# A change to a kernel

A Trainium2 kernel in Tile. Each change is traced through the code before it is run; then its result is given, and at the end why.

## The inputs

From the reference program:

~~~python
D_MODEL = 1024
BATCH = 1
SEQ = 2048
DEPTH = 2
N_MIXERS = 2
N_ATTN_LAYERS = (DEPTH + 1) // 2
N_POOL_LAYERS = DEPTH // 2
N_HEADS = 16
QK_NOPE_DIM = 64
QK_ROPE_DIM = 32
V_HEAD_DIM = 64
Q_LORA_RANK = 256
KV_LORA_RANK = 128
ROPE_THETA = 10000.0
Q_BLOCK = 128
POOL_WINDOWS = (2, 4, 8, 16)
N_POOL_GROUPS = 4
POOL_GROUP_DIM = D_MODEL // N_POOL_GROUPS
N_EXPERT_GROUPS = 8
EXPERTS_PER_GROUP = 8
N_EXPERTS = N_EXPERT_GROUPS * EXPERTS_PER_GROUP
TOP_K_IN_GROUP = 2
D_EXPERT = 256
EXPERT_BLOCK = 128
DEEPNORM_ALPHA = (2 * DEPTH) ** 0.25
DEEPNORM_BETA = (8 * DEPTH) ** -0.25
LN_EPS = 1e-5
RMS_EPS = 1e-6
kernel_name = 'mla_pool_hier_moe_deepnorm'
_drawn_inputs = setup_inputs
def setup_inputs(seed: int = 0) -> dict:
    key = jax.random.key(seed)
    ks = jax.random.split(key, 24)
    f32 = jnp.float32
    nrm = lambda k, shape, s: jax.random.normal(k, shape, f32) * s
    LAT = Q_LORA_RANK + KV_LORA_RANK + QK_ROPE_DIM
    return {
        'x': jax.random.normal(ks[0], (BATCH, SEQ, D_MODEL), f32),
        'positions': (jnp.arange(SEQ, dtype=jnp.int32)[None, :]
                      + jax.random.randint(ks[1], (BATCH, 1), 0, 4096, dtype=jnp.int32)),
        'ln_g': 1.0 + nrm(ks[2], (DEPTH, 2, D_MODEL), 0.02),
        'ln_b': nrm(ks[3], (DEPTH, 2, D_MODEL), 0.02),
        'mla_w_in': nrm(ks[4], (N_ATTN_LAYERS, D_MODEL, LAT), D_MODEL ** -0.5),
        'mla_q_norm': 1.0 + nrm(ks[5], (N_ATTN_LAYERS, Q_LORA_RANK), 0.02),
        'mla_w_uq': nrm(ks[6], (N_ATTN_LAYERS, Q_LORA_RANK, N_HEADS * (QK_NOPE_DIM + QK_ROPE_DIM)), Q_LORA_RANK ** -0.5),
        'mla_kv_norm': 1.0 + nrm(ks[7], (N_ATTN_LAYERS, KV_LORA_RANK), 0.02),
        'mla_w_ukv': nrm(ks[8], (N_ATTN_LAYERS, KV_LORA_RANK, N_HEADS * (QK_NOPE_DIM + V_HEAD_DIM)), KV_LORA_RANK ** -0.5),
        'mla_w_o': nrm(ks[9], (N_ATTN_LAYERS, N_HEADS * V_HEAD_DIM, D_MODEL), (N_HEADS * V_HEAD_DIM) ** -0.5 * DEEPNORM_BETA),
        'pool_w': nrm(ks[10], (N_POOL_LAYERS, N_POOL_GROUPS, POOL_GROUP_DIM, POOL_GROUP_DIM), POOL_GROUP_DIM ** -0.5 * DEEPNORM_BETA),
        'pool_b': nrm(ks[11], (N_POOL_LAYERS, D_MODEL), 0.02),
        'pool_scale': 1.0 + nrm(ks[12], (N_POOL_LAYERS, D_MODEL), 0.1),
        'moe_w_grp': nrm(ks[13], (DEPTH, D_MODEL, N_EXPERT_GROUPS), D_MODEL ** -0.5),
        'moe_b_grp': nrm(ks[14], (DEPTH, N_EXPERT_GROUPS), 0.01),
        'moe_w_exp': nrm(ks[15], (DEPTH, D_MODEL, N_EXPERTS), D_MODEL ** -0.5),
        'moe_b_exp': nrm(ks[16], (DEPTH, N_EXPERTS), 0.01),
        'moe_w1': nrm(ks[17], (DEPTH, N_EXPERTS, D_MODEL, D_EXPERT), D_MODEL ** -0.5),
        'moe_w3': nrm(ks[18], (DEPTH, N_EXPERTS, D_MODEL, D_EXPERT), D_MODEL ** -0.5),
        'moe_w2': nrm(ks[19], (DEPTH, N_EXPERTS, D_EXPERT, D_MODEL), D_EXPERT ** -0.5 * DEEPNORM_BETA),
    }
def setup_inputs(seed=0):
    import zlib
    import numpy as np
    out = dict(_drawn_inputs(seed))
    spreads = {}
    factors = {'mla_q_norm': 8.0,
     'mla_kv_norm': 8.0,
     'pool_b': 3.723,
     'moe_b_grp': 7.327,
     'moe_b_exp': 26.989}
    for name, (base, spread) in spreads.items():
        noise = np.random.default_rng([zlib.crc32(name.encode()), seed]).standard_normal(out[name].shape)
        drawn = base * np.exp(spread * noise) if base else spread * noise
        out[name] = __import__('jax').numpy.asarray(drawn.astype(out[name].dtype))
    for name, factor in factors.items():
        out[name] = (out[name] * factor).astype(out[name].dtype)
    return out
~~~

## The kernel

This version passes the check below. Parts that the changes do not touch are left out, as marked.

~~~python
import math
from contextlib import ExitStack
import numpy as np
import concourse.bass as bass
import concourse.tile as tile
from concourse import mybir
F32 = mybir.dt.float32
F32R = mybir.dt.float32r
BF16 = mybir.dt.bfloat16
I32 = mybir.dt.int32
U32 = mybir.dt.uint32
AF = mybir.ActivationFunctionType
ALU = mybir.AluOpType
AX = mybir.AxisListType
PSUM = bass.MemoryType.PSUM
DRAM = bass.MemoryType.DRAM
P = 128
S = 2048
D = 1024
NT = S // P
ND = D // P
# ... lines 22 to 27 stand in the diff
NWO = 5
LATE = -4
ROPE_AT = 0
MIX_AT = 44
LAST_AT = 64
NX = 4
NG = 8
NJ = 8
F = 256
NF = F // P
EMPTY = 1.0e6
H = 16
# ... lines 40 to 46 left out
TB = 512
# ... lines 48 to 56 left out
def make_consts(tc, pool):
    nc = tc.nc
    c = Consts()
    c.ident = pool.tile([P, P], F32, name="ident")
    nc.gpsimd.memset(c.ident, 1.0)
    nc.gpsimd.affine_select(c.ident, c.ident, pattern=[[-1, P]], compare_op=ALU.is_equal, fill=0.0,
                            base=0, channel_multiplier=1)
    c.ones = pool.tile([P, P], F32, name="ones")
    nc.gpsimd.memset(c.ones, 1.0)
    c.onesb = pool.tile([P, P], BF16, name="onesb")
    nc.gpsimd.memset(c.onesb, 1.0)
    c.trib = pool.tile([P, P], BF16, name="trib")
    nc.gpsimd.affine_select(c.trib, c.onesb, pattern=[[1, P]], compare_op=ALU.is_gt, fill=0.0,
                            base=0, channel_multiplier=-1)
    c.triinc = pool.tile([P, P], F32, name="triinc")
# ... lines 72 to 81 stand in the diff
    nc.vector.tensor_copy(c.iota, c.iotai)
    c.toki = pool.tile([P, NT], I32, name="toki")
# ... lines 84 to 89 stand in the diff
    active = []
    slot = min(starts)
    while active or any(k >= slot for k in starts):
        active += starts.pop(slot, [])
        for g in list(active):
            try:
                next(g)
# ... lines 97 to 102 left out
def split(nc, hi, lo, src, lo_engine=None):
    nc.scalar.copy(hi, src)
    (lo_engine or nc.vector).tensor_tensor(lo, src, hi.bitcast(F32), op=ALU.subtract)
# ... lines 106 to 165 left out
def projections(tc, c, I, QN, QR, K, KR, V, CS, after):
    nc = tc.nc
    with ExitStack() as ctx, ExitStack() as ctxa:
        pa = ctxa.enter_context(tc.tile_pool(name="pj0", bufs=2, reuse_waits="tile"))
        psa = ctxa.enter_context(tc.tile_pool(name="pj_ps0", bufs=2, space=PSUM, reuse_waits="tile"))
        p1 = ctx.enter_context(tc.tile_pool(name="pj1", bufs=1, side="right", reuse_waits="tile"))
        p2 = ctx.enter_context(tc.tile_pool(name="pj2", bufs=2, side="right", reuse_waits="tile"))
        ps = ctx.enter_context(tc.tile_pool(name="pj_ps", bufs=2, side="right", space=PSUM, reuse_waits="tile"))
        xr = {}
        def load_x(t):
            xr[t] = pa.tile([P, ND, 256], F32, name="xr")
            for j in range(2 if t == 0 else 1):
                sl = slice(j * P, (j + 1) * P) if t == 0 else slice(0, 256)
# ... lines 179 to 181 left out
            return [pool.tile(shape, F32R, name=nm + s, bufs=1) for s in "HL"]
# ... lines 183 to 201 left out
        def latents(t):
# ... lines 203 to 205 left out
            yield from wait_stages(4)
# ... lines 207 to 209 left out
            for h in range(2):
                hs = slice(4 * h, 4 * h + 4)
# ... lines 212 to 238 left out
            pc = psa.tile([P, 4, P], F32, name="pc")
# ... lines 240 to 243 left out
            sl = slice(tt * P, (tt + 1) * P)
# ... lines 245 to 251 left out
        def proj(b, col, w, ks, c0):
            cH, cL, kr = cc[b]
            pt = ps.tile([P, TB], F32, name="pt", bufs=4)
# ... lines 255 to 279 left out
        def key(b, tb, i):
            pt = proj(b, i, wkv, 1, 2)
            yield
            store(pt, K[2 * i:2 * i + 2, :, tb].rearrange("h d t -> (h d) t"), nc.vector.tensor_copy if i % 2 and b < NB - 1 else nc.scalar.copy)
        def query(b, tb, i):
            pt = proj(b, i, wuq, 2, 0)
            yield
            store(pt, QN[2 * i:2 * i + 2, :, tb].rearrange("h d t -> (h d) t"), nc.scalar.copy)
        def query_rope(b, tb, i):
            pt = proj(b, H // 2 + i, wuq, 2, 0)
# ... lines 290 to 293 left out
        def value(b, tb, tt):
            cH, cL, kr = cc[b]
            v = p2.tile([P, H * DV], F32, name="v")
            sl = slice(tt * P, (tt + 1) * P)
            pvs = []
            for j in range(2):
                pv = ps.tile([P, TB], F32, name="pt", bufs=4)
# ... lines 301 to 328 left out
        base = 4 + 4 * 3 + 17
# ... lines 330 to 343 left out
class Router:
    def __init__(self, tc, c, pool, work, psum, psum1, w_grp, b_grp, w_exp, b_exp, tag):
        nc = tc.nc
        self.tc, self.nc, self.c = tc, nc, c
        self.work, self.psum = work, psum
        self.wr = pool.tile([P, ND, NG + NE], F32, name="wr")
        nc.sync.dma_start(self.wr[:, :, 0:NG], w_grp.rearrange("(k p) g -> p k g", p=P))
        nc.sync.dma_start(self.wr[:, :, NG:], w_exp.rearrange("(k p) g -> p k g", p=P))
        self.br = pool.tile([P, NG + NE], F32, name="br")
        nc.scalar.dma_start(self.br[:, 0:NG], b_grp.partition_broadcast(P))
        nc.scalar.dma_start(self.br[:, NG:], b_exp.partition_broadcast(P))
        self.ohsum = pool.tile([P, NE], BF16, name=f"ohsum{tag}")
        nc.gpsimd.memset(self.ohsum, 0.0)
        self.exp_ = pool.tile([P, NT, 2], F32, name=f"rexp{tag}")
        self.pos = pool.tile([P, NT, 2], F32, name=f"rpos{tag}")
# ... lines 359 to 372 stand in the diff
        gi = w.tile([P, 8], U32, name="gi", bufs=4)
        nc.vector.max_index(gi, gm, lg[:, 0:NG])
        gf = w.tile([P, 1], F32, name="gf", bufs=4)
        nc.vector.tensor_copy(gf, gi[:, 0:1])
        goh = w.tile([P, NG], F32, name="goh", bufs=4)
        nc.vector.tensor_scalar(goh, c.iota[:, 0:NG], gf, None, op0=ALU.is_equal)
        ngm = w.tile([P, 1], F32, name="ngm", bufs=4)
        nc.vector.tensor_scalar(ngm, gm[:, 0:1], -1.0, None, op0=ALU.mult)
        ge = w.tile([P, NG], F32, name="ge", bufs=4)
# ... lines 382 to 388 stand in the diff
        nc.vector.tensor_reduce(es, tmp, axis=AX.X, op=ALU.add)
        em = w.tile([P, 8], F32, name="em", bufs=4)
        nc.vector.max(em, es)
        ei = w.tile([P, 8], U32, name="ei", bufs=4)
        nc.vector.max_index(ei, em, es)
        ef = w.tile([P, 2], F32, name="ef", bufs=4)
        nc.vector.tensor_copy(ef, ei[:, 0:2])
        g8 = w.tile([P, 1], F32, name="g8", bufs=4)
        nc.vector.tensor_scalar(g8, gf, float(NJ), None, op0=ALU.mult)
# ... lines 398 to 401 left out
        nc.vector.tensor_scalar(nem, em[:, 0:1], -1.0, None, op0=ALU.mult)
        pe = w.tile([P, 2], F32, name="pe", bufs=4)
        ps = w.tile([P, 1], F32, name="ps", bufs=4)
        nc.scalar.activation(pe, em[:, 0:2], AF.Exp, bias=nem, accum_out=ps)
# ... lines 406 to 409 left out
        nc.vector.tensor_scalar(self.val[:, t, :, 1], pe, rden, None, op0=ALU.mult)
        yield
        oh = w.tile([P, 2, NE], BF16, name="oh", bufs=4)
        for k in range(2):
            nc.vector.tensor_scalar(oh[:, k, :], c.iota[:, 0:NE], ex[:, k:k + 1], None, op0=ALU.is_equal)
        both = w.tile([P, NE], BF16, name="ohb", bufs=4)
        nc.vector.tensor_tensor(both, oh[:, 0, :], oh[:, 1, :], op=ALU.add)
        pr = self.psum.tile([P, NE], F32, name="plog")
# ... lines 418 to 425 stand in the diff
        for k in range(2):
            ohp = w.tile([P, P], F32, name="ohp", bufs=2)
            nc.vector.tensor_scalar(ohp, c.iota, self.pos[:, t, k:k + 1], None, op0=ALU.is_equal)
# ... lines 429 to 471 stand in the diff
        self.tc, self.nc, self.c = tc, tc.nc, c
        self.QN, self.QR, self.K, self.KR, self.V, self.M, self.R, self.OT = QN, QR, K, KR, V, M, R, OT
        self.kt, self.vs, self.qs, self.live = {}, {}, {}, {}
        self.ready, self.loaded = set(), set()
        self.order = [(hp, b) for hp in range(H // 2) for b in range(NB)]
        self.ctx = ExitStack()
        self.maxima_of_all = self.all_maxima()
    def pool(self, name, bufs, **kw):
        return self.ctx.enter_context(self.tc.tile_pool(name=name, bufs=bufs, reuse_waits="tile", **kw))
    def begin(self):
# ... lines 482 to 484 left out
        self.psm = self.pool("at_psm", 2, space=PSUM)
        self.maskb = p0.tile([P, P], F32, name="maskb")
        nc.gpsimd.memset(self.maskb, 0.0)
        nc.gpsimd.affine_select(self.maskb, self.maskb, pattern=[[-1, P]], compare_op=ALU.is_ge, fill=-1.0e30,
                                base=0, channel_multiplier=1)
        self.maskt = p0.tile([P, P], F32, name="maskt")
        nc.gpsimd.memset(self.maskt, 0.0)
        nc.gpsimd.affine_select(self.maskt, self.maskt, pattern=[[1, P]], compare_op=ALU.is_ge, fill=-1.0e30,
                                base=0, channel_multiplier=-1)
# ... lines 494 to 530 left out
    def maxima(self, hp, b):
# ... lines 532 to 551 left out
        nc.vector.tensor_reduce(mc, mx, axis=AX.X, op=ALU.max)
        yield
        yield
        pt = self.psm.tile([P, TB], F32, name="pm", bufs=2)
# ... lines 556 to 624 left out
            self.live[hp, b] = self.pso.tile([P, TB], F32, name="po", bufs=2), pe
        po, acc = self.live[hp, b]
        last = k == 4 * b + 3
# ... lines 628 to 691 left out
    def __init__(self, tc, pool, work, g, b, tag, queue=None):
        nc = tc.nc
        self.nc, self.work = nc, work
# ... lines 695 to 706 left out
def transposed(nc, c, ps, work, x, out):
    xT = work.tile([P, ND, P], F32, name="rxT")
    out.append(xT)
    for half in range(2):
        pt = ps.tile([P, 4, P], F32, name="rpt", bufs=2)
# ... lines 712 to 716 left out
class OutWeights:
# ... lines 718 to 722 left out
        return [pool.tile([P, D], F32R, name=f"wo{s}{k}") for s in "HL"]
    def fill(self, k, raw):
        self.nc.sync.dma_start(raw, self.w_o[k * P:(k + 1) * P, :])
        split(self.nc, *self.parts[k], raw)
def output_projection(tc, c, I, wo, OT, X1, rt_pool, prefetch):
    nc = tc.nc
    with ExitStack() as ctx:
        p1 = ctx.enter_context(tc.tile_pool(name="op1", bufs=1, reuse_waits="tile"))
        ps = ctx.enter_context(tc.tile_pool(name="op_ps", bufs=2, space=PSUM, reuse_waits="tile"))
        ps1 = ctx.enter_context(tc.tile_pool(name="op_ps1", bufs=1, space=PSUM, reuse_waits="tile"))
        w = ctx.enter_context(tc.tile_pool(name="op2", bufs=2, reuse_waits="tile"))
        for k in range(NWO, ND):
            wo.parts.append(wo.pair(p1, k))
            wo.fill(k, w.tile([P, D], F32, name="z", bufs=4))
        rt = Router(tc, c, rt_pool, w, ps, ps1, I["w_grp"][0], I["b_grp"][0], I["w_exp"][0], I["b_exp"][0], "0")
        norm = Norm(tc, p1, w, I["ln_g"][0, 0], I["ln_b"][0, 0], "00")
        loads = []
        def token_tile(t):
            sl = slice(t * P, (t + 1) * P)
# ... lines 742 to 748 left out
            for half in range(2):
                pz = ps.tile([P, 512], F32, name="pz", bufs=3)
                hs = slice(half * 512, half * 512 + 512)
                n = 0
                for k in range(ND):
                    for a, b in ((0, 0), (1, 0), (0, 1)):
                        nc.tensor.matmul(pz, o[:, a, k, :], wo.parts[k][b][:, hs], start=(n == 0), stop=(n == 3 * ND - 1))
                        n += 1
                yield
                nc.vector.scalar_tensor_tensor(z[:, hs], z[:, hs], ALPHA, pz, op0=ALU.mult, op1=ALU.add,
                                               accum_out=total[:, half:half + 1])
            yield from norm(z, z, total)
            nc.scalar.dma_start(X1[sl, :], z)
            yield
            xT = []
            yield from transposed(nc, c, ps1, w, z, xT)
# ... lines 765 to 771 stand in the diff
def residual(nc, w, X, Y, sl, out, loads, x=None):
    t0 = sl.start
    ya = w.tile([P, D], F32, name="rya", bufs=6)
    nc.sync.dma_start(ya, Y[sl, :])
    yb = w.tile([P, D], F32, name="ryb")
    loads.append(nc.sync.dma_start(yb, Y[t0 + S:t0 + S + P, :]))
    if x is None:
        x = w.tile([P, D], F32, name="rx")
        nc.sync.dma_start(x, X[sl, :])
    yield
    nc.gpsimd.tensor_tensor(ya, ya, yb, op=ALU.add)
# ... lines 783 to 786 left out
class PoolMixer:
# ... lines 788 to 795 left out
    def build(self, row, square):
# ... lines 797 to 802 left out
        for g, win in enumerate((2, 4, 8, 16)):
            yield
            first, same, before = (b[:, g, :] for b in self.band)
            nc.gpsimd.affine_select(same, c.ones, pattern=[[1, P]], compare_op=ALU.is_ge, fill=0.0,
                                    base=0, channel_multiplier=-1)
            nc.gpsimd.affine_select(same, same, pattern=[[-1, P]], compare_op=ALU.is_gt, fill=0.0,
                                    base=win, channel_multiplier=1)
            cnt = square()
# ... lines 811 to 816 left out
            nc.gpsimd.affine_select(before, before, pattern=[[-1, P]], compare_op=ALU.is_gt, fill=0.0,
                                    base=win - P, channel_multiplier=1)
# ... lines 819 to 838 left out
def pool_layer(tc, c, I, mixer, X1, Y, X3, rt_pool, prefetch):
    nc = tc.nc
    with ExitStack() as ctx:
        p1 = ctx.enter_context(tc.tile_pool(name="pl1", bufs=1, reuse_waits="tile"))
        ps = ctx.enter_context(tc.tile_pool(name="pl_ps", bufs=2, space=PSUM, reuse_waits="tile"))
        ps1 = ctx.enter_context(tc.tile_pool(name="pl_ps1", bufs=1, space=PSUM, reuse_waits="tile"))
        w = ctx.enter_context(tc.tile_pool(name="pl2", bufs=2, reuse_waits="tile"))
        band, pw, ag, cpair, csel = mixer.band, mixer.pw, mixer.ag, mixer.cpair, mixer.csel
        x2s, loads = {}, []
        n2 = rt = None
        def token_tile(t):
            sl = slice(t * P, (t + 1) * P)
# ... lines 851 to 859 left out
            for half in range(2):
                pt = ps1.tile([P, 4, P], F32, name="rpt", bufs=2)
# ... lines 862 to 872 left out
            for half in range(2):
                hs = slice(half * 512, half * 512 + 512)
# ... lines 875 to 881 left out
                nc.vector.scalar_tensor_tensor(r[:, hs], pz.rearrange("p a b -> p (a b)"), 1.0, r[:, hs],
                                               op0=ALU.mult, op1=ALU.add, accum_out=total[:, half:half + 1])
            x3 = w.tile([P, D], F32, name="x3")
            yield from n2(x3, r, total)
            nc.scalar.dma_start(X3[sl, :], x3)
            yield
            xT = []
            yield from transposed(nc, c, ps1, w, x3, xT)
            yield
            yield from rt.tile(t, lambda k: xT[0][:, k, :])
        def setup():
            nonlocal n2, rt
            with tc.issue_after(loads[-1].ins):
                n2 = Norm(tc, p1, w, I["ln_g"][1, 0], I["ln_b"][1, 0], "10")
            rt = Router(tc, c, rt_pool, w, ps, ps1, I["w_grp"][1], I["b_grp"][1], I["w_exp"][1], I["b_exp"][1], "1")
# ... lines 897 to 903 stand in the diff
class Moe:
    def __init__(self, tc, c, X, Y, w1, w3, w2, wpool, tag):
        self.tc, self.nc, self.c = tc, tc.nc, c
        self.X, self.Y = X, Y
        self.w1, self.w3, self.w2 = w1, w3, w2
        self.wpool, self.tag = wpool, tag
# ... lines 910 to 919 stand in the diff
        nc.sync.dma_start(w13[:, :, 1, :], self.w3[e].rearrange("(k p) f -> p k f", p=P))
        w2 = pool.tile([P, NF, D], F32, name="w2")
        self.loaded = nc.sync.dma_start(w2, self.w2[e].rearrange("(k p) d -> p k d", p=P))
        return w13, w2
    def gather(self, xg, idx):
        self.last["Pool"] = self.nc.gpsimd.indirect_dma_start(
            out=xg, out_offset=None, in_=self.X, in_offset=bass.IndirectOffsetOnAxis(ap=idx, axis=0),
            bounds_check=S - 1, oob_is_err=False)
        return xg
    def scatter(self, y, idx):
        st = self.nc.gpsimd.indirect_dma_start(
            out=self.Y, out_offset=bass.IndirectOffsetOnAxis(ap=idx, axis=0), in_=y, in_offset=None,
            bounds_check=2 * S - 1, oob_is_err=False)
# ... lines 933 to 944 stand in the diff
            pt = self.psum.tile([P, 4, P], F32, name="pt", bufs=2)
            for j in range(4):
                k = half * 4 + j
# ... lines 948 to 1045 stand in the diff
                for x in self.last.values():
                    behind.enter_context(self.tc.issue_after(x.ins))
                if i > until or i == NE:
                    next(aside, None)
                if i in FLEX_AT:
                    j = len(self.flex)
                    self.flex.append(self.table(self.bl[:, 0, j:j + 1], self.bl[:, 1, j:j + 1], j))
        self.xf = [self.gather(self.xg[(NP + j) % 3], self.flex[j][1]) for j in range(NFLEX)]
    def counts(self):
        nc, c, r, pool = self.nc, self.c, self.r, self.pool
# ... lines 1056 to 1072 stand in the diff
        nc.vector.tensor_scalar(cmp, thr, cnt[:, 0:1], None, op0=ALU.is_lt)
        ov = col("ov1")
        nc.vector.tensor_reduce(ov, cmp, axis=AX.X, op=ALU.add)
        pcum = self.psum.tile([P, 2, F], F32, name="ph", bufs=2)
        nc.tensor.matmul(pcum[:NE, 0, 0:1], c.triinc[:NE, :NE], ov, start=True, stop=True)
        cum = col("cum", 2)
        nc.vector.tensor_copy(cum[:, 1:2], pcum[:NE, 0, 0:1])
        nc.vector.tensor_tensor(cum[:, 0:1], cum[:, 1:2], ov, op=ALU.subtract)
        member, after = col("member", NE), col("after", NE)
        nc.vector.tensor_scalar(member, c.iota[:NE, 0:NE], cum[:, 0:1], None, op0=ALU.is_ge)
        nc.vector.tensor_scalar(after, c.iota[:NE, 0:NE], cum[:, 1:2], None, op0=ALU.is_ge)
        nc.vector.tensor_tensor(member, member, after, op=ALU.subtract)
# ... lines 1085 to 1091 stand in the diff
        nc.tensor.matmul(pb[:, 0, 0:2 * NE], c.ones[:NE, :], vals, start=True, stop=True)
        nc.tensor.matmul(pb[:, 0, 2 * NE:3 * NE], c.ones[:NE, :], member, start=True, stop=True)
        nc.tensor.matmul(pb[:, 0, 3 * NE:3 * NE + 1], c.ones[:NE, :], ov, start=True, stop=True)
        self.bl = pool.tile([P, 2, NE], F32, name="bl", bufs=1)
        bl = self.bl
        valid = pool.tile([P, NE], F32, name="valid", bufs=1)
        nc.vector.tensor_copy(valid, pb[:, 0, 2 * NE:3 * NE])
        nc.vector.tensor_tensor(bl[:, 0, :], pb[:, 0, 0:NE], valid, op=ALU.subtract)
        nc.vector.tensor_scalar(bl[:, 1, :], valid, float(-FAR), float(FAR), op0=ALU.mult, op1=ALU.add)
        nc.vector.tensor_tensor(bl[:, 1, :], bl[:, 1, :], pb[:, 0, NE:2 * NE], op=ALU.add)
        nc.vector.scalar_tensor_tensor(bl[:, 1, :], c.iota[:, 0:NE], float(P), bl[:, 1, :], op0=ALU.mult, op1=ALU.add)
        nb = pool.tile([1, 2], F32, name="nb", bufs=1)
        nc.vector.tensor_copy(nb[:, 0:1], pb[0:1, 0, 3 * NE:3 * NE + 1])
        nc.vector.tensor_scalar(nb[:, 1:2], nb[:, 0:1], float(-NFLEX), 0.0, op0=ALU.add, op1=ALU.max)
        self.total = pool.tile([1, 2], I32, name="total", bufs=1)
        nc.vector.tensor_copy(self.total, nb)
        self.ei = pool.tile([1, NFLEX], I32, name="ei", bufs=1)
# ... lines 1109 to 1111 left out
    def table(self, expert, first, tag):
        nc, c, r, pool = self.nc, self.c, self.r, self.pool
        sel = pool.tile([P, NT * 2], F32, name="sel", bufs=1)
        nc.vector.tensor_scalar(sel, r.exp_.rearrange("p t k -> p (t k)"), expert, None, op0=ALU.is_equal)
        vs = pool.tile([P, NT * 2, 2], F32, name="vs", bufs=1)
        nc.vector.tensor_tensor(vs, r.val.rearrange("p t k v -> p (t k) v"),
                                sel.unsqueeze(2).broadcast_to([P, NT * 2, 2]), op=ALU.mult)
        pr = pool.tile([P, NT * 2], F32, name="prl", bufs=1)
        nc.vector.tensor_scalar(pr, r.pos.rearrange("p t k -> p (t k)"), first, None, op0=ALU.subtract)
        pt = self.psum.tile([P, NF, P], F32, name="pt2", bufs=1)
        for i in range(NT * 2):
            oh = pool.tile([P, P], F32, name="ohv", bufs=2)
            nc.vector.tensor_scalar(oh, c.iota, pr[:, i:i + 1], None, op0=ALU.is_equal)
            nc.tensor.matmul(pt[:, 0, 0:2], oh, vs[:, i, :], start=(i == 0), stop=(i == NT * 2 - 1))
# ... lines 1126 to 1141 stand in the diff
            for j in range(NFLEX + 1):
                if j < NFLEX:
                    h = self.up(xT.pop(j), 0, w[j][0], self.flex[j][0])
                if j + 1 < NFLEX:
                    xT[j + 1] = self.new_xT()
                    self.turn(self.xf[j + 1], xT[j + 1])
                if j > 0:
                    self.scatter(self.down(hT.pop(j - 1), w[j - 1][1]), self.flex[j - 1][2])
                if j < NFLEX:
                    hT[j] = self.turn_h(h)
        n = nc.values_load(self.total[:, 1:2], min_val=0, max_val=NE, skip_runtime_bounds_check_because=why)
        with tc.For_i(0, n):
            self.scat = []
            joh = pool.tile([P, NE], F32, name="joh", bufs=1)
            nc.vector.tensor_scalar(joh, c.iota[:, 0:NE], self.jt, None, op0=ALU.is_equal)
            jm = pool.tile([P, 2, NE], F32, name="jm", bufs=1)
            nc.vector.tensor_tensor(jm, self.bl, joh.unsqueeze(1).broadcast_to([P, 2, NE]), op=ALU.mult)
            eb = pool.tile([P, 2], F32, name="eb", bufs=1)
            nc.vector.tensor_reduce(eb, jm, axis=AX.X, op=ALU.add)
# ... lines 1161 to 1167 stand in the diff
            self.scatter(self.down(self.turn_h(self.up(xT, 0, w13, g)), w2), idst)
def program(tc, I, out):
    nc = tc.nc
    with ExitStack() as ctx:
        dp = ctx.enter_context(tc.tile_pool(name="dram", bufs=1, space=DRAM))
        cp = ctx.enter_context(tc.tile_pool(name="consts", bufs=1, reuse_waits="tile"))
        X1 = dp.tile([S, D], F32, name="X1")
        X3 = dp.tile([S, D], F32, name="X3")
        Y = [dp.tile([2 * S, D], F32, name=f"Y{i}") for i in range(2)]
# ... lines 1177 to 1184 left out
        OT = dp.tile([2, H * DV, S], F32, name="OT")
        c = make_consts(tc, cp)
        rp = ctx.enter_context(tc.tile_pool(name="rt", bufs=1, reuse_waits="tile"))
# ... lines 1188 to 1190 left out
        wo = OutWeights(tc, I, wos.enter_context(tc.tile_pool(name="wo", bufs=1, side="right", reuse_waits="tile")))
# ... lines 1192 to 1194 left out
        def experts(i, rt, until, aside):
            with tc.tile_pool(name="mp", bufs=2, reuse_waits="tile") as mp, tc.tile_pool(name="mps", bufs=2, space=PSUM, reuse_waits="tile") as mps, ExitStack() as ex:
                extra = ex.enter_context(tc.tile_pool(name="wx", bufs=1, side="right", reuse_waits="tile"))
# ... lines 1198 to 1202 left out
        rt = output_projection(tc, c, I, wo, OT, X1, rp, moe[0].prefetch)
        wos.close()
        with ExitStack() as mix:
# ... lines 1206 to 1211 left out
            rt = pool_layer(tc, c, I, mixers[0], X1, Y[0], X3, rp, moe[1].prefetch)
        last, norms, xs = ctx.enter_context(ExitStack()), [], []
        def ending(row, square):
            pool = last.enter_context(tc.tile_pool(name="fin0", bufs=1, side="right", reuse_waits="tile"))
            with tc.issue_after(moe[1].loaded.ins):
                norms.append(Norm(tc, pool, None, I["ln_g"][1, 1], I["ln_b"][1, 1], "11", nc.sync))
                for t in range(NX):
                    xs.append(pool.tile([P, D], F32, name=f"fx{t}"))
# ... lines 1220 to 1222 left out
        with tc.tile_pool(name="fin2", bufs=6, reuse_waits="tile") as w:
            norm = norms[0]
            norm.work = w
            def token_tile(t):
                sl = slice(t * P, (t + 1) * P)
# ... lines 1228 to 1233 left out
def kernel(**inputs):
# ... lines 1235 to 1268 left out
    I = {k[3:-5]: nc.dram_tensor(k, v.shape, mybir.dt.from_np(v.dtype), kind="ExternalInput").ap()
# ... lines 1270 to 1275 left out
~~~

## The check

Each version is built for the chip and then run in the instruction-level simulator with its race detector on. The run must end, and the outputs must be finite and agree with the reference within bounds. A version can fail by a data race, a semaphore race, a deadlock, NaN or inf, wrong values, a read of memory that it has not written, or a refusal by the build. The simulator fills memory that was never written with NaN and refuses most reads of bytes that still belong to an earlier tile. Tile gives a tile its slot at its first write; tiles of one tag take their slots in the order in which the code first writes them, while other ready work may be reordered; a deadlock over slots is found when the kernel is built.

## Change 1, to the kernel above

~~~diff
--- before.py
+++ after.py
@@ -22,6 +22,10 @@
 NE = 64
 NP = NE // 2
 HP = P // 2
+HB = 32
+SL = P + HB
+ORDER_AT = 9
+FETCH_AT = 30
 NFLEX = 3
 FLEX_AT = (12, 24, 36)
 FAR = 8192
@@ -72,10 +76,11 @@
     nc.gpsimd.affine_select(c.triinc, c.ones, pattern=[[1, P]], compare_op=ALU.is_ge, fill=0.0,
                             base=0, channel_multiplier=-1)
     c.fold = pool.tile([P, P], F32, name="fold")
-    nc.gpsimd.affine_select(c.fold[:, 0:HP], c.ones[:, 0:HP], pattern=[[-1, HP]], compare_op=ALU.is_equal, fill=0.0,
+    nc.gpsimd.memset(c.fold[:, HB:HP], 0.0)
+    nc.gpsimd.affine_select(c.fold[:, 0:HB], c.ones[:, 0:HB], pattern=[[-1, HB]], compare_op=ALU.is_equal, fill=0.0,
                             base=0, channel_multiplier=1)
     nc.gpsimd.affine_select(c.fold[:, HP:], c.ones[:, HP:], pattern=[[1, HP]], compare_op=ALU.is_equal, fill=0.0,
-                            base=HP + 1 - P - HP, channel_multiplier=1)
+                            base=HP + 1 - SL, channel_multiplier=1)
     c.iotai = pool.tile([P, P], I32, name="iotai")
     nc.gpsimd.iota(c.iotai, pattern=[[1, P]], base=0, channel_multiplier=0)
     c.iota = pool.tile([P, P], F32, name="iota")
@@ -84,6 +89,12 @@
     nc.gpsimd.iota(c.toki, pattern=[[P, NT]], base=1, channel_multiplier=1)
     c.tok1 = pool.tile([P, NT], F32, name="tok1")
     nc.vector.tensor_copy(c.tok1, c.toki)
+    c.half = pool.tile([P, 2], F32, name="half")
+    nc.vector.tensor_scalar(c.half[:, 0:1], c.tok1[:, 0:1], HP + 0.5, None, op0=ALU.is_lt)
+    nc.vector.tensor_scalar(c.half[:, 1:2], c.tok1[:, 0:1], HP + 0.5, None, op0=ALU.is_gt)
+    c.row = pool.tile([P, 1], F32, name="row")
+    nc.vector.tensor_scalar(c.row, c.half[:, 1:2], float(-HP), -1.0, op0=ALU.mult, op1=ALU.add)
+    nc.vector.tensor_tensor(c.row, c.row, c.tok1[:, 0:1], op=ALU.add)
     return c
 def run_slots(starts):
     starts = {k: list(v) for k, v in starts.items()}
@@ -359,14 +370,17 @@
         self.val = pool.tile([P, NT, 2, 2], F32, name=f"rval{tag}")
         for k in range(2):
             nc.gpsimd.tensor_scalar(self.val[:, :, k, 0], c.tok1, 1.0, float(k * S), op0=ALU.mult, op1=ALU.add)
-        self.ptab = psum1.tile([P, 2, NE], F32, name="ptab")
+        self.ptab = psum1.tile([P, P], F32, name="ptab")
+        self.perm = pool.tile([P, 2, NE], F32, name=f"perm{tag}")
+        self.order = pool.tile([1, NE], I32, name=f"order{tag}")
+        self.arranged = False
     def tile(self, t, xT):
         nc, c, w = self.nc, self.c, self.work
         pl = self.psum.tile([P, NG + NE], F32, name="plog")
         for k in range(ND):
             nc.tensor.matmul(pl, xT(k), self.wr[:, k, :], start=(k == 0), stop=(k == ND - 1))
         yield
-        lg = w.tile([P, NG + NE], F32, name="lg", bufs=4)
+        lg = w.tile([P, NG + NE], F32, name="lg", bufs=3)
         nc.vector.tensor_tensor(lg, pl, self.br, op=ALU.add)
         gm = w.tile([P, 8], F32, name="gm", bufs=4)
         nc.vector.max(gm, lg[:, 0:NG])
@@ -382,7 +396,7 @@
         gs = w.tile([P, 1], F32, name="gs", bufs=4)
         nc.scalar.activation(ge, lg[:, 0:NG], AF.Exp, bias=ngm, accum_out=gs)
         yield
-        tmp = w.tile([P, NJ, NG], F32, name="esel", bufs=4)
+        tmp = w.tile([P, NJ, NG], F32, name="esel", bufs=3)
         nc.vector.tensor_tensor(tmp, lg[:, NG:].rearrange("p (g j) -> p j g", g=NG),
                                 goh.unsqueeze(1).broadcast_to([P, NJ, NG]), op=ALU.mult)
         es = w.tile([P, NJ], F32, name="es", bufs=4)
@@ -418,8 +432,11 @@
         nc.tensor.matmul(pr, c.onesb, self.ohsum, start=True, stop=False)
         nc.tensor.matmul(pr, c.trib, both, start=False, stop=True)
         nc.gpsimd.tensor_tensor(self.ohsum, self.ohsum, both, op=ALU.add)
-        yield
-        rk = w.tile([P, 2, NE], F32, name="rk", bufs=4)
+        if t == ORDER_AT:
+            twice = w.tile([P, 2, NE], BF16, name="oh", bufs=4)
+            nc.vector.tensor_copy(twice, self.ohsum.unsqueeze(1).broadcast_to([P, 2, NE]))
+        yield
+        rk = w.tile([P, 2, NE], F32, name="rk", bufs=3)
         nc.vector.tensor_tensor(rk, oh, pr.unsqueeze(1).broadcast_to([P, 2, NE]), op=ALU.mult)
         nc.vector.tensor_reduce(self.pos[:, t, :], rk, axis=AX.X, op=ALU.add)
         yield
@@ -429,43 +446,80 @@
             ov = w.tile([P, 2, NE], F32, name="ov", bufs=2)
             nc.vector.tensor_tensor(ov, oh[:, k, :].unsqueeze(1).broadcast_to([P, 2, NE]),
                                     self.val[:, t, k, :].unsqueeze(2).broadcast_to([P, 2, NE]), op=ALU.mult)
-            nc.tensor.matmul(self.ptab, ohp, ov, start=(t == 0 and k == 0), stop=(t == NT - 1 and k == 1))
+            nc.tensor.matmul(self.ptab, ov.rearrange("p v e -> p (v e)"), ohp, start=(t == 0 and k == 0),
+                             stop=(t == NT - 1 and k == 1))
+        if t == ORDER_AT:
+            yield from self.arrange(twice)
+    def arrange(self, twice):
+        nc, c, w = self.nc, self.c, self.work
+        pk = self.psum.tile([P, NG + NE], F32, name="plog")
+        nc.tensor.matmul(pk[:, 0:NE], c.onesb, twice[:, 0, :], start=True, stop=True)
+        nc.tensor.matmul(pk[:, NE:NE + 1], twice.rearrange("p v e -> p (v e)"), c.onesb[:, 0:1], start=True, stop=True)
+        yield
+        every = w.tile([P, 2, NE], F32, name="ov", bufs=2)[:, 0]
+        nc.vector.scalar_tensor_tensor(every, pk[:, 0:NE], float(NE), c.iota[:, 0:NE], op0=ALU.mult, op1=ALU.add)
+        mine = w.tile([P, 1], F32, name="mine", bufs=1)
+        nc.vector.scalar_tensor_tensor(mine, pk[:, NE:NE + 1], float(NE), c.row, op0=ALU.mult, op1=ALU.add)
+        yield
+        above = w.tile([P, 2, NE], F32, name="ov", bufs=2)[:, 0]
+        nc.vector.tensor_scalar(above, every, mine, None, op0=ALU.is_gt)
+        rank = w.tile([P, 1], F32, name="erank", bufs=1)
+        nc.vector.tensor_reduce(rank, above, axis=AX.X, op=ALU.add)
+        late = w.tile([P, 1], F32, name="late", bufs=1)
+        nc.vector.tensor_scalar(late, rank, NP - 0.5, None, op0=ALU.is_gt)
+        col = w.tile([P, 1], F32, name="ecol", bufs=1)
+        nc.vector.tensor_scalar(col, rank, -2.0, float(NE + NP - 1), op0=ALU.mult, op1=ALU.add)
+        nc.vector.scalar_tensor_tensor(col, col, late, rank, op0=ALU.mult, op1=ALU.add)
+        yield
+        for v in range(2):
+            nc.vector.tensor_scalar(self.perm[:, v, :], c.iota[:, 0:NE], col, c.half[:, v:v + 1], op0=ALU.is_equal, op1=ALU.mult)
+        po = self.psum.tile([P, NG + NE], F32, name="plog")
+        nc.tensor.matmul(po[0:1, 0:NE], c.row[0:NE], self.perm[0:NE, 0, :], start=True, stop=True)
+        yield
+        nc.vector.tensor_copy(self.order, po[0:1, 0:NE])
+        self.arranged = True
     def finish(self, pool, tag):
         nc, c, w = self.nc, self.c, self.work
-        tab = w.tile([P, 2, NE], F32, name="ftab", bufs=1)
-        nc.vector.tensor_copy(tab, self.ptab)
+        val = w.tile([P, 2, NP], F32, name="fval", bufs=1)
+        nc.gpsimd.memset(val, 0.0)
+        flat = w.tile([P, P], F32, name="ohp", bufs=2)
+        nc.vector.tensor_copy(flat, self.ptab)
+        pt = self.psum.tile([P, 2, NE], F32, name="plog")
+        nc.tensor.matmul(pt, flat, self.perm.rearrange("p v e -> p (v e)"), start=True, stop=True)
+        tab = w.tile([P, 2, NE], F32, name="rk", bufs=3)
+        nc.vector.tensor_copy(tab, pt)
         pf = self.psum.tile([P, 2, NP], F32, name="plog")
         nc.tensor.matmul(pf, c.fold, tab[:, :, NP:], start=True, stop=True)
         fb = w.tile([P, 2, NP], F32, name="ffb", bufs=1)
         nc.vector.tensor_copy(fb, pf)
-        sh, own = slice(HP, P), slice(0, HP)
+        sh, own, few = slice(HP, P), slice(0, HP), slice(0, HB)
+        free = w.tile([P, NP], F32, name="ffree", bufs=1)
+        nc.vector.tensor_scalar(free[sh], tab[sh, 0, 0:NP], 0.5, None, op0=ALU.is_lt)
         for v in range(2):
-            nc.vector.scalar_tensor_tensor(fb[sh, v, :], tab[sh, 0, 0:NP], 0.5, fb[sh, v, :], op0=ALU.is_lt, op1=ALU.mult)
+            nc.vector.tensor_tensor(fb[sh, v, :], fb[sh, v, :], free[sh], op=ALU.mult)
+        nc.vector.tensor_copy(val[own, 0, :], tab[own, 0, 0:NP])
+        nc.vector.tensor_tensor(val[sh, 0, :], tab[sh, 0, 0:NP], fb[sh, 0, :], op=ALU.add)
+        nc.vector.tensor_copy(val[few, 1, :], fb[few, 0, :])
+        self.isrc, self.idst = slot_rows(nc, w, pool, val.rearrange("p a b -> p (a b)"), NE, tag)
         self.gate = pool.tile([P, NE], F32, name=f"gate{tag}")
         nc.vector.tensor_copy(self.gate[:, 0:NP], tab[:, 1, 0:NP])
         nc.vector.tensor_copy(self.gate[own, NP:], fb[sh, 1, :])
-        nc.vector.tensor_copy(self.gate[sh, NP:], fb[own, 1, :])
-        val = w.tile([P, 2, NP], F32, name="fval", bufs=1)
-        nc.gpsimd.memset(val, 0.0)
-        nc.vector.tensor_copy(val[own, 0, :], tab[own, 0, 0:NP])
-        nc.vector.tensor_tensor(val[sh, 0, :], tab[sh, 0, 0:NP], fb[sh, 0, :], op=ALU.add)
-        nc.vector.tensor_copy(val[own, 1, :], fb[own, 0, :])
-        self.isrc, self.idst = slot_rows(nc, w, pool, val.rearrange("p a b -> p (a b)"), NE, tag)
+        nc.vector.tensor_copy(self.gate[HP:HP + HB, NP:], fb[few, 1, :])
 def slot_rows(nc, w, pool, val, n, tag):
-    v = w.tile([P, n], F32, name="srv", bufs=1)
-    nc.vector.tensor_copy(v, val)
+    if val.space != bass.MemoryType.SB:
+        v = w.tile([P, n], F32, name="srv", bufs=1)
+        nc.vector.tensor_copy(v, val)
+        val = v
     em = w.tile([P, n], F32, name="sre", bufs=1)
-    nc.vector.tensor_scalar(em, v, 0.5, EMPTY, op0=ALU.is_lt, op1=ALU.mult)
+    nc.vector.tensor_scalar(em, val, 0.5, EMPTY, op0=ALU.is_lt, op1=ALU.mult)
     d = w.tile([P, n], F32, name="srd", bufs=1)
-    nc.vector.scalar_tensor_tensor(d, v, -1.0, em, op0=ALU.add, op1=ALU.add)
+    nc.vector.scalar_tensor_tensor(d, val, -1.0, em, op0=ALU.add, op1=ALU.add)
     hi = w.tile([P, n], F32, name="srh", bufs=1)
     nc.vector.tensor_scalar(hi, d, S - 0.5, float(-S), op0=ALU.is_gt, op1=ALU.mult)
-    s = w.tile([P, n], F32, name="srs", bufs=1)
-    nc.vector.tensor_tensor(s, d, hi, op=ALU.add)
+    isrc = pool.tile([P, n], I32, name=f"isrc{tag}")
+    nc.vector.tensor_tensor(isrc, d, hi, op=ALU.add)
     idst = pool.tile([P, n], I32, name=f"idst{tag}")
     nc.vector.tensor_copy(idst, d)
-    isrc = pool.tile([P, n], I32, name=f"isrc{tag}")
-    nc.vector.tensor_copy(isrc, s)
     return isrc, idst
 class Attention:
     def __init__(self, tc, c, QN, QR, K, KR, V, M, R, OT):
@@ -765,7 +819,7 @@
             yield
             yield from rt.tile(t, lambda k: xT[0][:, k, :])
         starts = {3 * t: [token_tile(t)] for t in range(NT)}
-        starts[30] = starts[30] + [prefetch(lambda: loads[-1])]
+        starts.setdefault(FETCH_AT, []).append(prefetch(lambda: rt, lambda: loads[-1]))
         run_slots(starts)
         rt.finish(rt_pool, "0")
     return rt
@@ -897,7 +951,7 @@
             yield
         starts = {3 * t: [token_tile(t)] for t in range(NT)}
         starts[3].append(setup())
-        starts[30] = starts[30] + [prefetch(lambda: loads[-1])]
+        starts.setdefault(FETCH_AT, []).append(prefetch(lambda: rt, lambda: loads[-1]))
         run_slots(starts)
         rt.finish(rt_pool, "1")
     return rt
@@ -910,10 +964,12 @@
         self.ahead = 3
         self.w, self.scat, self.last = {}, [], {}
     @staticmethod
-    def expert(i):
+    def place(i):
         return i // 2 + i % 2 * NP
-    def load(self, e, pool=None):
+    def load(self, number, pool=None):
         nc = self.nc
+        e = nc.values_load(number, engines=[mybir.EngineType.SP], min_val=0, max_val=NE - 1,
+                           skip_runtime_bounds_check_because="a number of an expert, or 0 past the list's end")
         pool = pool or self.wpool
         w13 = pool.tile([P, ND, 2, F], F32, name="w13")
         nc.sync.dma_start(w13[:, :, 0, :], self.w1[e].rearrange("(k p) f -> p k f", p=P))
@@ -933,12 +989,16 @@
         for s in self.scat:
             self.tc.declare_no_dep(st.ins, s.ins, reason="every row of the result is written once")
         self.scat.append(st)
+    def load_next(self, i, pool=None):
+        j = self.place(i)
+        self.w[i] = self.load(self.r.order[0:1, j:j + 1], pool)
     def gather_pair(self, p):
         r = self.r
+        b = p % 3 * HB
         return (self.gather(self.xg[p % 3], r.isrc[:, p:p + 1]),
-                self.gather(self.xb[p % 3], r.isrc[0:HP, NP + p:NP + p + 1]))
+                self.gather(self.xb[b:b + HB], r.isrc[0:HB, NP + p:NP + p + 1]))
     def new_xT(self):
-        return [self.pool.tile([P, ND, P + HP], F32R, name=f"xT{s}", bufs=2) for s in "HL"]
+        return [self.pool.tile([P, ND, SL], F32R, name=f"xT{s}", bufs=2) for s in "HL"]
     def turn(self, xg, xT):
         nc = self.nc
         for half in range(2):
@@ -948,98 +1008,107 @@
                 nc.tensor.transpose(pt[:, j], xg[:, k * P:(k + 1) * P], self.c.ident)
             hi, lo = (t[:, half * 4:half * 4 + 4, 0:P] for t in xT)
             split(nc, hi, lo, pt)
-    def turn_b(self, xb, xT):
+    def turn_b(self, p, xb, xT):
         nc = self.nc
-        pt = self.psum.tile([P, ND, HP], F32, name="ptb", bufs=1)
+        pt = self.psum.tile([P, ND, HB], F32, name="ptb", bufs=1)
+        b = p % 3 * HB
         for k in range(ND):
-            nc.tensor.transpose(pt[:, k, :], xb[:, k * P:(k + 1) * P], self.c.ident[0:HP, 0:HP])
+            nc.tensor.transpose(pt[:, k, :], xb[:, k * P:(k + 1) * P], self.c.ident[b:b + HB, b:b + HB])
         split(nc, xT[0][:, :, P:], xT[1][:, :, P:], pt)
     def up(self, xT, which, w13, gate):
         nc = self.nc
-        sl = slice(which * HP, which * HP + P)
+        n = SL - HP if which else P
+        sl = slice(SL - n if which else 0, SL if which else P)
         ph = self.psum.tile([P, 2, F], F32, name="ph", bufs=2)
         for k0 in range(0, ND, 2):
             wH, wL = (self.pool.tile([P, 2, 2, F], F32R, name=f"w{s}", bufs=3) for s in "HL")
             split(nc, wH, wL, w13[:, k0:k0 + 2])
             for k in range(2):
                 for a, b in ((0, wH), (1, wH), (0, wL)):
-                    nc.tensor.matmul(ph, xT[a][:, k0 + k, sl], b[:, k], start=(k0 + k == 0 and b is wH and a == 0),
+                    nc.tensor.matmul(ph[:n], xT[a][:, k0 + k, sl], b[:, k], start=(k0 + k == 0 and b is wH and a == 0),
                                      stop=(k0 + k == ND - 1 and b is wL))
         sg = self.pool.tile([P, F], F32, name="sg", bufs=2)
-        self.last["Act"] = nc.scalar.activation(sg, ph[:, 0, :], AF.Silu)
+        self.last["Act"] = nc.scalar.activation(sg[:n], ph[:n, 0, :], AF.Silu)
         h = self.pool.tile([P, F], F32, name="h", bufs=2)
-        self.last["DVE"] = nc.vector.scalar_tensor_tensor(h, sg, gate, ph[:, 1, :], op0=ALU.mult, op1=ALU.mult)
+        self.last["DVE"] = nc.vector.scalar_tensor_tensor(h[:n], sg[:n], gate[:n], ph[:n, 1, :], op0=ALU.mult, op1=ALU.mult)
         return h
     def turn_h(self, h, which=0):
         nc = self.nc
+        n = SL - HP if which else P
         pt = self.psum.tile([P, NF, P], F32, name="pt2", bufs=1)
         for k in range(NF):
-            nc.tensor.transpose(pt[:, k, :], h[:, k * P:(k + 1) * P], self.c.ident)
+            nc.tensor.transpose(pt[:, k, :n], h[:n, k * P:(k + 1) * P], self.c.ident[:n, :n])
         hT = self.pool.tile([P, NF, P], F32, name="hT", bufs=2)
-        if which == 0:
-            nc.vector.tensor_copy(hT, pt)
-        else:
-            nc.vector.tensor_copy(hT[:, :, HP:], pt[:, :, 0:HP])
-            nc.scalar.copy(hT[:, :, 0:HP], pt[:, :, HP:])
+        nc.vector.tensor_copy(hT[:, :, :n], pt[:, :, :n])
         return hT
-    def down(self, hT, w2, y1=None):
+    def down(self, hT, w2, y1=None, yb=None):
         nc = self.nc
-        y = self.pool.tile([P, D], F32, name="y", bufs=2) if y1 is None else self.pool.tile([HP, D], F32, name="yb", bufs=2)
+        y = self.pool.tile([P, D], F32, name="y", bufs=2) if y1 is None else y1
         for half in range(2):
             hs = slice(half * 512, half * 512 + 512)
             py = self.psum.tile([P, 512], F32, name="py", bufs=2)
             for k in range(NF):
-                nc.tensor.matmul(py, hT[:, k, :], w2[:, k, hs], start=(k == 0), stop=(k == NF - 1))
+                f = dict(start=k == 0, stop=k == NF - 1)
+                if y1 is None:
+                    nc.tensor.matmul(py, hT[:, k, :], w2[:, k, hs], **f)
+                else:
+                    nc.tensor.matmul(py[HP:], hT[:, k, 0:HP], w2[:, k, hs], **f)
+                    nc.tensor.matmul(py[0:HB], hT[:, k, HP:HP + HB], w2[:, k, hs], **f)
             if y1 is None:
                 (nc.scalar.copy if half == 0 else nc.vector.tensor_copy)(y[:, hs], py)
             else:
                 nc.vector.tensor_tensor(y1[HP:, hs], y1[HP:, hs], py[HP:, :], op=ALU.add)
-                nc.scalar.copy(y[:, hs], py[0:HP, :])
+                nc.scalar.copy(yb[:, hs], py[0:HB, :])
         return y
-    def prefetch(self, last):
+    def prefetch(self, rt, last):
+        while rt() is None or not rt().arranged:
+            yield
+        self.r = rt()
         for i in range(self.ahead):
             with self.tc.issue_after(last().ins):
-                self.w[i] = self.load(self.expert(i))
+                self.load_next(i)
             yield
     def main(self, rt, pool, psum, extra, until, aside):
         self.r, self.pool, self.psum = rt, pool, psum
         nc, r = self.nc, rt
         self.xg = [pool.tile([P, D], F32, name=f"xg{i}", bufs=1) for i in range(3)]
-        self.xb = [pool.tile([HP, D], F32, name=f"xb{i}", bufs=1) for i in range(3)]
-        for t in self.xg + self.xb:
+        self.xb = pool.tile([3 * HB, D], F32, name="xb", bufs=1)
+        yb = pool.tile([2 * HB, D], F32, name="yb", bufs=1)
+        for t in self.xg + [self.xb]:
             nc.gpsimd.memset(t, 0.0)
         xg = {p: self.gather_pair(p) for p in range(2)}
         xT = {0: self.new_xT()}
         g = xg.pop(0)
         self.turn(g[0], xT[0])
-        self.turn_b(g[1], xT[0])
+        self.turn_b(0, g[1], xT[0])
         hT, y1 = {}, None
         for i in range(NE + 1):
             p, side = i // 2, i % 2
             for j in range(max(self.w) + 1, min(NE, i + (5 if i + 4 < until else 4))):
-                self.w[j] = self.load(self.expert(j), extra if j % 4 == 3 and j < until else None)
+                self.load_next(j, extra if j % 4 == 3 and j < until else None)
             if i == min(until + 1, NE):
                 aside = aside()
             if side == 0 and p + 2 < NP:
                 xg[p + 2] = self.gather_pair(p + 2)
             if i < NE:
-                e = self.expert(i)
+                e = self.place(i)
                 h = self.up(xT[p], side, self.w[i][0], r.gate[:, e:e + 1])
             if side == 0 and p + 1 < NP:
                 xT[p + 1] = self.new_xT()
                 self.turn(xg[p + 1][0], xT[p + 1])
             if side == 1 and p + 1 < NP:
-                self.turn_b(xg.pop(p + 1)[1], xT[p + 1])
+                self.turn_b(p + 1, xg.pop(p + 1)[1], xT[p + 1])
             if i == 0:
                 self.counts()
             if i > 0:
                 q = (i - 1) // 2
-                y = self.down(hT.pop(i - 1), self.w.pop(i - 1)[1], None if (i - 1) % 2 == 0 else y1)
-                if i % 2 == 0:
+                if i % 2:
+                    y1 = self.down(hT.pop(i - 1), self.w.pop(i - 1)[1])
+                else:
+                    b = q % 2 * HB
+                    self.down(hT.pop(i - 1), self.w.pop(i - 1)[1], y1, yb[b:b + HB])
                     self.scatter(y1, r.idst[:, q:q + 1])
-                    self.scatter(y, r.idst[0:HP, NP + q:NP + q + 1])
-                else:
-                    y1 = y
+                    self.scatter(yb[b:b + HB], r.idst[0:HB, NP + q:NP + q + 1])
             if i < NE:
                 hT[i] = self.turn_h(h, side)
             with ExitStack() as behind:
@@ -1056,17 +1125,25 @@
         self.flex = []
         def col(name, n=1):
             return pool.tile([NE, n], F32, name=name, bufs=1)
-        other = pool.tile([P, NE], BF16, name="other", bufs=1)
-        nc.gpsimd.memset(other[:, 0:NP], 0.0)
-        nc.vector.tensor_copy(other[:, NP:], r.ohsum[:, 0:NP])
         pc = self.psum.tile([P, 2, F], F32, name="ph", bufs=2)
         nc.tensor.matmul(pc[:NE, 0, 0:1], r.ohsum, c.onesb[:, 0:1], start=True, stop=True)
-        nc.tensor.matmul(pc[:NE, 0, 1:2], other, c.onesb[:, 0:1], start=True, stop=True)
-        cnt = col("cnt", 2)
-        nc.vector.tensor_copy(cnt, pc[:NE, 0, 0:2])
-        lim = col("lim")
-        nc.vector.tensor_scalar(lim, cnt[:, 1:2], float(HP), float(P), op0=ALU.max, op1=ALU.min)
-        nc.vector.tensor_scalar(lim, lim, -1.0, float(P + HP), op0=ALU.mult, op1=ALU.add)
+        own = col("cown", 2)
+        nc.vector.tensor_copy(own[:, 0:1], pc[:NE, 0, 0:1])
+        nc.vector.tensor_copy(own[:, 1:2], c.tok1[:NE, 0:1])
+        perm = r.perm[:NE, 0, :]
+        other = col("other", NE)
+        nc.gpsimd.memset(other[:, 0:NP], 0.0)
+        nc.vector.tensor_copy(other[:, NP:], perm[:, 0:NP])
+        pc = self.psum.tile([P, 2, F], F32, name="ph", bufs=2)
+        nc.tensor.matmul(pc[:NE, 0, 0:2], perm, own, start=True, stop=True)
+        nc.tensor.matmul(pc[:NE, 0, 2:3], other, own[:, 0:1], start=True, stop=True)
+        cnt = col("cnt", 3)
+        nc.vector.tensor_copy(cnt, pc[:NE, 0, 0:3])
+        lim, first = col("lim"), col("cfirst")
+        nc.vector.tensor_scalar(lim, cnt[:, 2:3], float(HP), float(P), op0=ALU.max, op1=ALU.min)
+        nc.vector.tensor_scalar(first, c.tok1[:NE, 0:1], NP + 0.5, float(HB), op0=ALU.is_lt, op1=ALU.mult)
+        nc.vector.scalar_tensor_tensor(lim, lim, -1.0, first, op0=ALU.mult, op1=ALU.add)
+        nc.vector.tensor_scalar(lim, lim, float(SL), None, op0=ALU.add)
         thr = col("thr", S // P)
         nc.vector.tensor_scalar(thr, c.iota[:NE, 0:S // P], float(P), lim, op0=ALU.mult, op1=ALU.add)
         cmp = col("cmp", S // P)
@@ -1085,7 +1162,7 @@
         first = col("first")
         nc.vector.tensor_scalar(first, cum[:, 0:1], float(-P), lim, op0=ALU.mult, op1=ALU.add)
         vals = col("vals", 2 * NE)
-        nc.vector.tensor_scalar(vals[:, 0:NE], member, c.tok1[:NE, 0:1], None, op0=ALU.mult)
+        nc.vector.tensor_scalar(vals[:, 0:NE], member, cnt[:, 1:2], None, op0=ALU.mult)
         nc.vector.tensor_scalar(after, member, float(FAR), float(-FAR), op0=ALU.mult, op1=ALU.add)
         nc.vector.tensor_scalar(vals[:, NE:], member, first, None, op0=ALU.mult)
         pb = self.psum.tile([P, 2, F], F32, name="ph", bufs=2)
@@ -1126,16 +1203,13 @@
         g = pool.tile([P, 1], F32, name=f"govf{tag}", bufs=1)
         nc.vector.tensor_copy(g, pt[:, 0, 1:2])
         return (g, *slot_rows(nc, pool, pool, pt[:, 0, 0:1], 1, f"ovf{tag}"))
-    def block_expert(self, ap):
-        return self.nc.values_load(ap, engines=[mybir.EngineType.SP], min_val=0, max_val=NE - 1,
-                                   skip_runtime_bounds_check_because="a number of an expert, or 0 past the list's end")
     def overflow(self):
         nc, tc, c, pool = self.nc, self.tc, self.c, self.pool
         why = "4096 choices leave fewer than 64 blocks without a slot"
         n = nc.values_load(self.total[:, 0:1], min_val=0, max_val=NE, skip_runtime_bounds_check_because=why)
         with tc.If(n > 0):
             self.scat = []
-            w = [self.load(self.block_expert(self.ei[:, j:j + 1])) for j in range(NFLEX)]
+            w = [self.load(self.ei[:, j:j + 1]) for j in range(NFLEX)]
             xT = {0: self.new_xT()}
             self.turn(self.xf[0], xT[0])
             hT = {}
@@ -1161,7 +1235,7 @@
             nc.vector.tensor_scalar(self.jt, self.jt, 1.0, None, op0=ALU.add)
             ei = pool.tile([1, 1], I32, name="eit", bufs=1)
             nc.vector.tensor_copy(ei, eb[0:1, 0:1])
-            w13, w2 = self.load(self.block_expert(ei))
+            w13, w2 = self.load(ei)
             g, isrc, idst = self.table(eb[:, 0:1], eb[:, 1:2], "")
             xT = self.new_xT()
             self.turn(self.gather(self.xg[0], isrc), xT)
~~~

### Trace

1. Hunks in order.
- Constants: HB = 32, SL = 160, ORDER_AT = 9, FETCH_AT = 30.
- `c.fold`: columns 0:32 diagonal, 32:64 zero, 64:128 with base -95; new `c.half`, `c.row`.
- Router: `ptab` becomes [128,128], transposed; new `perm`, `order`; `lg`, `esel`, `rk` at 3 bufs.
- `tile`: at t = 9 `twice` (tag "oh"), then `arrange` (tags "plog", "ov").
- `finish`, `slot_rows`: table permuted by a matmul; `gate` and `val` rebuilt; `isrc` written as I32.
- `prefetch` takes `rt`; `load` reads the expert number into a register.
- Gathers, `turn_b`, `up`, `turn_h`, `down`, `main`: 32-row slices of `xb` [96,D] and `yb` [64,D], xT width 160.
- `counts`: permuted counts, new `lim`; `block_expert` removed.

2. Constants. `tok1[:,0]` = p+1, so `half` marks p<64 and p≥64, and `row` = p mod 64. The condition p + j - 95 = 0 gives `fold[p, 64+j]` = 1 at p = 95 - j. Output row r in 64..127 takes second-expert slot 159 - r (95 down to 32); rows 0..31 take slots 0..31. The memset covers columns 32:64, so `fold` is fully written.

3. `arrange`. `twice` copies `ohsum` after tile 9's add. `pk[:,0:64]` is each expert's count; `pk[p,64]` is the count of expert p mod 64. Does the second `start=True` harm the first result? The Trainium skill, "PSUM — Partial Sum Buffer", says it clears written-bits and not data, and nothing accumulates afterwards. `every` = 64·count + e is unique, so `rank` is a permutation. `col`: rank<32 gives rank; otherwise 95 - 2·rank + rank, so rank 32 → 63, rank 63 → 32. `order[col]` is the expert number, exact in fp32.

4. Slots in `arrange`. "plog" has 2 slots. `token_tile` has left-out lines, but tiles start 3 slots apart and each `tile` stage has a fixed offset: `pl` written at stage a, read a+1; `pr` written a+2, read a+3; `pk` written a+4, read a+5; `po` written a+7, read a+8. In slot a+5, tile 9 reads `pk` before tile 10 (later in `active`) writes its `pr`; only tile 10's `pl` and `pk` were live, and that `pl` was read at a+4. Each plog tile is read one stage after its write, before two newer ones are written. "ov": `every` written a+5, `above` a+6 reading `every`, both read out in a+6; tile 10's `ov` tiles come at a+7. "oh": `twice` lives a+2 to a+4, `oh` a+2 to a+4, at most three of four live. No cycle.

5. `prefetch` yields until `arranged`, so `order` is traced as written before `load_next`. `rt() is None` covers `pool_layer` before `setup`. Tile 9 starts at slot 27, and the generator finishes.

6. `finish`. `ptab[(v e), pos]` = ovᵀ·ohp. `pt[pos,(v' j)]` = Σ flat[(v e),pos]·perm[(v e),v',j], and `half` keeps v = v', so `tab[pos,v,col]` holds. Token values up to 4096 pass through one-hot fp32 matmuls. `tab` on "rk" with [P,2,64] matches that tag's shape. `free[sh]` is written and read on 64:128 only. `val[32:,1,:]` stays 0 from the memset and maps to EMPTY rows. Each two-input instruction on `sh` here starts both inputs at partition 64.

7. `gate` writers: `[:,0:32]` all rows; `[own, NP:]` rows 0:64; `[HP:HP+HB, NP:]` rows 64:96. Rows 96:128 of columns 32:64 are unwritten. Is that read? Side 1 has n = 160 - 64 = 96, and `gate[:n]` stops at row 95. Side 0 uses columns 0:32. Closed by `gate[:n]`.

8. Side 1 layout. `sl` = 64:160: h rows 0:64 are shared slots 64:128, rows 64:96 are `xb` slots 0:31, matching step 7. `sg`, `h`, `hT` are written and read on `:n`. In `down`, `hT[:,k,0:64]` goes to `py[64:]`, `hT[:,k,64:96]` to `py[0:32]`. Two groups are open in one bank, both with `start` at k = 0: quadrants 2-3 and quadrant 0. The same skill page says groups in different quadrants of a bank are independent. Both matmuls use the full 128 rows, so no row-tile conflict arises. Readers `py[HP:]` on VectorE and `py[0:HB]` on ScalarE touch written partitions only. `y1[HP:]` with a PSUM input, both at 64, is legal.

9. Does side 0 put a wrong value in shared rows held by the second expert? `gate[:,0:32]` there is `tab[:,1,0:NP]` = 0, so y1 is 0 and the side-1 add supplies the value. Conversely `fb[sh,1]` is multiplied by `free`, adding 0 on first-expert rows.

10. `xb` slices. b = p%3·32 = 0, 32, 64. Pairs 0, 1 gather first; at i = 2p pair p+2 gathers into slice (p+2)%3, while `turn_b(p+1)` reads slice (p+1)%3 at i = 2p+1. Slice p%3 was last read at i = 2p-1 and is refilled at i = 2p+2. Last: p+2 = 31 at i = 58, slice 1; read at i = 61. The memset covers skipped rows. Index rows 0:32 feed destination rows b:b+32; whether the builder demands equal start partitions, the Trainium skill does not say.

11. `turn_b`. `xb[b:b+32]` and `ident[b:b+32,b:b+32]` start at the same partition, as "TensorE: Matmul & The Clock Gate" requires of the row position. That page warns through its tiling section that row groups run concurrently; the PSUM page says different row tiles must not write one bank at once. All 8 transposes of one call share row tile b. The next call, with another b, takes the single "ptb" slot only after `split` has read it. `ptb` is 1 KiB, one bank. Transposes on 96 partitions with `ident[:96,:96]` start at 0.

12. `yb`: b = q%2·32, both halves copied before `scatter`. Scatter q's read and the write at q+2 are on the same tile and tracked; `declare_no_dep` joins scatters only.

13. `counts`. `cnt[col]` = (count, expert+1, partner count). First columns: partner 0 → clamp 64, `lim` = -64 + 32 + 160 = 128. Second columns with partner count c: `lim` = 160 - clamp(c). Check: free rows r ≥ max(c,64) carry slots 159 - r ≤ 159 - c, so slots below 160 - c; c = 64 gives 96, c = 128 gives 32. Matches `fold`. `vals` uses `cnt[:,1:2]`, and `bl` subtracts `valid` to give the real expert. "cfirst" and "first" are distinct tags. Two "ph" tiles in turn: the first is read into `own` before reuse.

14. Registers and space. `load` now does 64 static `values_load` on SP per layer; the register limit is not stated in the Trainium skill. SBUF per partition: `perm` adds 512 B and `order` 256 B per router plus small columns; `lg`, `esel`, `rk` and `yb` each drop a buffer; `xb` falls from 12 to 4 KiB. The total cannot be formed. PSUM bank counts are unchanged.

15. Weighing. No fault follows from the printed lines. The riskiest new accesses are the partly written `gate`, closed by `gate[:n]` with n = 96, and the two groups in `py`, closed by the slices `py[HP:]` and `py[0:HB]` in separate quadrants. The open points are build-side: offset-partition gathers and transposes, SP registers, space in the router phases. The forecast is a pass.

Verdict before the run: it passes the check (chance of passing: 66 in 100).

### Result

The version passed the check.

## Why change 1 passed

A near version read memory that it had not written, or went out of bounds:

~~~text
RuntimeError: Attempt to read data for sbuf tensor order1_20578 (id: 2802) accessed memory that's uninitialized
~~~

From that version to this one:

~~~diff
--- before.py
+++ after.py
@@ -26,5 +26,5 @@
 SL = P + HB
 ORDER_AT = 9
-FETCH_AT = 52
+FETCH_AT = 30
 NFLEX = 3
 FLEX_AT = (12, 24, 36)
@@ -374,4 +374,5 @@
         self.perm = pool.tile([P, 2, NE], F32, name=f"perm{tag}")
         self.order = pool.tile([1, NE], I32, name=f"order{tag}")
+        self.arranged = False
     def tile(self, t, xT):
         nc, c, w = self.nc, self.c, self.work
@@ -477,4 +478,5 @@
         yield
         nc.vector.tensor_copy(self.order, po[0:1, 0:NE])
+        self.arranged = True
     def finish(self, pool, tag):
         nc, c, w = self.nc, self.c, self.work
@@ -1060,4 +1062,6 @@
         return y
     def prefetch(self, rt, last):
+        while rt() is None or not rt().arranged:
+            yield
         self.r = rt()
         for i in range(self.ahead):
~~~

The weakest place was the new table `self.order`. Its only writer is `nc.vector.tensor_copy(self.order, po[0:1, 0:NE])` at the end of `arrange`; `load_next` reads it through `values_load`.

Tile tracks dependencies from each tile's access history while the code is traced, so a read traced before the write has no writer to wait for. The trace order here is the slot order of `run_slots`. The deciding rule comes from the code: `while rt() is None or not rt().arranged: yield` holds `prefetch` back until `self.arranged = True`, which follows the copy. The first load is then traced after the write, whatever `FETCH_AT` is.

The near version lacked the flag and the loop and relied on `FETCH_AT = 52`. Its message names `order1`, the table of the router tagged "1" in `pool_layer`. The reader is not named, but only `load_next` reads `order`, and its calls in `main` are traced after `arrange` has ended, so the read is a `load_next` of `prefetch`. Tile 9 starts at slot 27, so slot 52 is 25 slots into it, and the message implies the copy came later than that read. The stage count lies in left-out lines.

On a chip the unchecked register would likely select a wrong or out-of-range expert (not run). The simulator pass does not prove the offset-partition gathers or transposes on a chip.

The trace in hindsight. Step 5 decided it: "`prefetch` yields until `arranged`" names the guard that the near version lacked. Step 15 ranked `gate` and `py` as riskier.

One count is off: step 14, "64 static `values_load` on SP per layer"; that is the 64 expert loads alone, and `overflow` adds 3 for `NFLEX` and 1 in the loop, 68 through `load`.

Step 4's stage offsets are false from `pr` on. Three printed `yield`s stand between the write of `pl` and the write of `pr`, so `pr`, `oh` and `twice` are written at a+3 at the earliest, not at a+2. Every later offset moves by at least one as well: `pk` to a+5, `every` to a+6, `above` to a+7, `po` to a+8 and the copy into `order` to a+9, at the earliest. The step's conclusion, no cycle over slots, is borne out by the build. The pass settles the build doubts: offset-partition gathers and transposes, SP registers, space.

To carry over. When a change makes a generator read a table that another generator writes under `run_slots`, check that the read is traced after the write: a gate on the write having been traced ensures it, a fixed slot number does so if the write's last stage comes before that slot, and does not if it comes after it. Check each layer separately, since here the fixed slot failed on the second router's table.
